# A change to a kernel

A Trainium2 kernel in Tile. Each change is traced through the code before it is run; then its result is given, and at the end why.

## The inputs

From the reference program:

~~~python
D_MODEL = 2048
BATCH = 1
SEQ = 256
DEPTH = 2
N_EVEN = (DEPTH + 1) // 2
N_ODD = DEPTH // 2
A_HEAD_DIM = 64
A_HEADS = D_MODEL // 128
A_KV_HEADS = A_HEADS // 8
A_WIDTH = A_HEADS * A_HEAD_DIM
A_KV_WIDTH = A_KV_HEADS * A_HEAD_DIM
WINDOW = 128
A_BLOCK = 128
ROPE_THETA = 10000.0
B_HEAD_DIM = 128
B_HEADS = (D_MODEL // 2) // B_HEAD_DIM
B_WIDTH = B_HEADS * B_HEAD_DIM
B_CHUNK = 16
LB_FLOOR = 1e-30
C_HEAD_DIM = 128
C_HEADS = D_MODEL // C_HEAD_DIM
C_WIDTH = C_HEADS * C_HEAD_DIM
C_BLOCK = 128
EVEN_SPLITS = [A_WIDTH, A_KV_WIDTH, A_KV_WIDTH, A_WIDTH, B_WIDTH, B_WIDTH, B_WIDTH, B_WIDTH]
EVEN_IN = sum(EVEN_SPLITS)
EVEN_MIX = A_WIDTH + B_WIDTH
ODD_IN = 4 * C_WIDTH
EPS = 1e-6
HEAD_DIM = 128
N_HEADS = D_MODEL // HEAD_DIM
BRANCH_WIDTH = N_HEADS * HEAD_DIM
DSWA_PATTERNS = ((128, 1), (512, 4), (2048, 16))
N_GROUPS = 3
DSWA_QBLOCK = 128
MOBA_BLOCK = 256
MOBA_TOPK = 3
MOBA_QCHUNK = 16
N_MIXERS = 2
N_A = (DEPTH + 1) // 2
N_B = DEPTH // 2
NEG = -1e30
def setup_inputs(seed=0):
    out = dict(first_inputs(seed))
    for name, value in second_inputs(seed + 1).items():
        if name != "x":
            out[name + "_2"] = value
    return out
def setup_inputs(seed=0):
    import zlib
    import numpy as np
    out = dict(_drawn_inputs(seed))
    spreads = {}
    factors = {'ln_even': 4.323,
     'q_norm_a': 8.0,
     'k_norm_a': 8.0,
     'sinks_a': 8.0,
     'g_norm_b': 6.285,
     'ln_odd': 5.235,
     'norm_w_2': 8.0,
     'mod_b_2': 5.685,
     'final_norm_w_2': 2.843}
    for name, (base, spread) in spreads.items():
        noise = np.random.default_rng([zlib.crc32(name.encode()), seed]).standard_normal(out[name].shape)
        drawn = base * np.exp(spread * noise) if base else spread * noise
        out[name] = __import__('jax').numpy.asarray(drawn.astype(out[name].dtype))
    for name, factor in factors.items():
        out[name] = (out[name] * factor).astype(out[name].dtype)
    return out
~~~

## The kernel

This version passes the check below. Parts that the changes do not touch are left out, as marked.

~~~python
from collections import deque
from contextlib import ExitStack
import numpy as np
import concourse.bass as bass
import concourse.tile as tile
from concourse import mybir
from concourse._compat import with_exitstack
F32 = mybir.dt.float32
F32R = mybir.dt.float32r
I32 = mybir.dt.int32
AF = mybir.ActivationFunctionType
ALU = mybir.AluOpType
AX = mybir.AxisListType
D = 2048
NT = 256
NKC = 16
EPS = 1e-6
NEG = -1e30
RAW_B, HI_B, LO_B = 4, 5, 4
PAGE_B, T2_B = 9, 10
C_ID, C_ONE, C_NONE, C_NU, C_LT, C_LE, C_LET, C_GTT, C_COS, C_SIN = (
    0, 128, 256, 384, 512, 640, 768, 896, 1024, 1088)
C_W = 1152
L_W = 1536
def _consts():
    i = np.arange(128)
    cp = np.zeros((128, C_W), np.float32)
    cp[:, C_ID:C_ID + 128] = np.eye(128)
    cp[:, C_ONE:C_ONE + 128] = 1.0
    cp[:, C_NONE:C_NONE + 128] = -1.0
    cp[:, C_NU:C_NU + 128] = -(i[:, None] > i[None, :]).astype(np.float32)
    cp[:, C_LT:C_LT + 128] = i[:, None] < i[None, :]
    cp[:, C_LE:C_LE + 128] = i[None, :] <= i[:, None]
    cp[:, C_LET:C_LET + 128] = i[:, None] <= i[None, :]
    cp[:, C_GTT:C_GTT + 128] = i[:, None] > i[None, :]
    half = 32
    inv = (1.0 / (np.float32(10000.0) ** (np.arange(half, dtype=np.float32) / np.float32(half))))
# ... lines 38 to 45 left out
        same = (i[:, None] // (2 * m)) == (i[None, :] // (2 * m))
# ... lines 47 to 58 left out
    def __init__(self):
        self.hi = [None] * 4
        self.lo = [None] * 4
class Chunk:
    def __init__(self, w, c0, n, mode="x", bm=False, done=None, done_b=None, kind="in"):
        self.w, self.c0, self.n, self.mode, self.bm = w, c0, n, mode, bm
        self.done, self.done_b, self.kind = done, done_b, kind
        self.ps = None
        self.pieces = []
        self.started = set()
class Raw:
    def __init__(self, kind, src, k, n):
        self.kind, self.src, self.k, self.n = kind, src, k, n
        self.t = None
        self.left = 0
class Piece:
    def __init__(self, raw, k0, nk, n, kc0):
        self.raw, self.k0, self.nk, self.n, self.kc0 = raw, k0, nk, n, kc0
        self.hi = self.lo = None
class ModUnit:
    def __init__(self, raw, part, col, kg, j):
        self.raw, self.part, self.col, self.kg, self.j = raw, part, col, kg, j
@with_exitstack
def two_stacks_kernel(ctx: ExitStack, tc: tile.TileContext, A, out, layers="EODM"):
    nc = tc.nc
    V, S, G, PE = nc.vector, nc.scalar, nc.gpsimd, nc.tensor
    P = lambda **k: ctx.enter_context(tc.tile_pool(**k))
    p_c = P(name="c", bufs=1)
    p_act = P(name="act", bufs=12)
    p_raw = P(name="raw", bufs=RAW_B)
    p_hi = P(name="whi", bufs=HI_B)
    p_lo = P(name="wlo", bufs=LO_B)
    p_pg = P(name="pg", bufs=PAGE_B)
    p_t2 = P(name="t2", bufs=T2_B)
    p_sm = P(name="sm", bufs=40)
    p_ps = P(name="ps", bufs=2, space=bass.MemoryType.PSUM)
    p_pb = P(name="pb", bufs=4, space=bass.MemoryType.PSUM)
    p_dr = P(name="dr", bufs=1, space=bass.MemoryType.DRAM)
    def page(n="pg"):
        return p_pg.tile([128, 1024], F32, tag="pg", name=n)
    def t2(n="t2"):
        return p_t2.tile([128, 512], F32, tag="t2", name=n)
    def sm(n="sm"):
        return p_sm.tile([128, 16], F32, tag="sm", name=n)
    def bank(n="bk"):
        return p_pb.tile([128, 512], F32, tag="b", name=n)
    def act32r(n):
        return p_act.tile([128, 4, 256], F32R, tag="a", name=n)
    def mm(o, l, r, start=True, stop=True, **k):
        PE.matmul(o, l, r, start=start, stop=stop, skip_group_check=True, **k)
    def tr(o, i):
        PE.transpose(o, i, ident)
    def act(o, i, f, **k):
        S.activation(o, i, f, **k)
    def tt(o, a, b, op):
        V.tensor_tensor(o, a, b, op=op)
    def ts(o, a, s1, s2, op0, op1=None):
        if op1 is None:
            V.tensor_scalar(o, a, s1, None, op0=op0)
        else:
            V.tensor_scalar(o, a, s1, s2, op0=op0, op1=op1)
    def stt(o, a, s, b, op0, op1):
        V.scalar_tensor_tensor(o, a, s, b, op0=op0, op1=op1)
    MUL, ADD, SUB, MAX, MIN = ALU.mult, ALU.add, ALU.subtract, ALU.max, ALU.min
    x = p_c.tile([128, 2, D], F32, name="x")
    cp = p_c.tile([128, C_W], F32, name="cp")
    mh = p_c.tile([128, 16], F32, name="mh")
    cs = p_c.tile([128, 16], F32, name="cs")
    x1 = p_c.tile([1, 128], F32, name="x1")
    ident = cp[:, C_ID:C_ID + 128]
    ones = cp[:, C_ONE:C_ONE + 128]
    pri, bg = deque(), deque()
    width = [2]
    def adv(g):
        try:
            next(g)
            return True
        except StopIteration:
            return False
    def pump(npri=1):
        for _ in range(npri):
            if pri and not adv(pri[0]):
                pri.popleft()
        for g in list(bg)[:width[0]]:
            if not adv(g):
                bg.remove(g)
    def flush_pri():
        while pri:
            if not adv(pri[0]):
                pri.popleft()
    def flush_until(cond, what):
        n = 0
        while not cond():
            pump()
            n += 1
            assert n < 4000, what
# ... lines 155 to 159 left out
    def dma_ahead(most=RAW_B):
        while raws and live_raw[0] < most:
            r = raws.popleft()
            r.t = p_raw.tile([128, 2048], F32, tag="r", name="raw")
            nc.sync.dma_start(r.t.rearrange("p (k n) -> p k n", n=r.n), r.src)
            live_raw[0] += 1
    def raw_done(r):
        r.left -= 1
        if r.left == 0:
            live_raw[0] -= 1
    def split_hi():
        while hi_ptr and n_hi[0] < HI_B and hi_ptr[0].raw.t is not None:
            p = hi_ptr.popleft()
            p.hi = p_hi.tile([128, 1024], F32R, tag="h", name="whi")
            act(p.hi, p.raw.t[:, p.k0 * p.n:(p.k0 + p.nk) * p.n], AF.Copy)
            n_hi[0] += 1
    def split_lo(maxmod=2):
        nm = 0
        while units:
            u = units[0]
            if u.raw.t is None:
                return
            if isinstance(u, ModUnit):
                if nm >= maxmod:
                    return
                nm += 1
                mod_unit(u)
            else:
                if n_lo[0] >= LO_B or u.hi is None:
                    return
                u.lo = p_lo.tile([128, 1024], F32R, tag="l", name="wlo")
                V.tensor_sub(u.lo, u.raw.t[:, u.k0 * u.n:(u.k0 + u.nk) * u.n], u.hi.bitcast(F32))
                n_lo[0] += 1
            units.popleft()
            raw_done(u.raw)
            dma_ahead()
    def ahead():
        split_hi()
        split_lo()
        dma_ahead()
        split_hi()
    def release(p):
        p.hi = p.lo = None
        n_hi[0] -= 1
        n_lo[0] -= 1
    mod_acc = {}
    mod_cols = {}
    mod_row = {}
    def mod_unit(u):
        key = (u.part, u.col)
        src = u.raw.t[:, u.j * 512:(u.j + 1) * 512]
        kc = u.kg * 4 + u.j
        if kc == 0:
            mod_acc[key] = t2("macc")
            ts(mod_acc[key], src, cs[:, 0:1], None, MUL)
        else:
            stt(mod_acc[key], src, cs[:, kc:kc + 1], mod_acc[key], MUL, ADD)
        if kc == NKC - 1:
            bg.appendleft(mod_fin(key))
    def mod_fin(key):
        part, col = key
        acc = mod_acc.pop(key)
        if col == 0:
            mod_cols[part] = sm("mcol")
        mc = mod_cols[part]
        yield
        yield
        bk = bank("mb")
        for j in range(4):
            mm(bk[:, j:j + 1], acc[:, j * 128:(j + 1) * 128], ones[:, 0:1])
        V.tensor_copy(mc[:, col * 4:col * 4 + 4], bk[:, 0:4])
        yield
        if col == 3:
            yield
            i, p = part
            bk = bank("mr")
            tr(bk[0:16, 0:128], mc[:, 0:16])
            r = t2("mrow")
            G.dma_start(r[0:16, 0:128], A["mod_b_2"][i, p * D:(p + 1) * D].rearrange("(a b) -> a b", b=128))
            if p == 1:
                G.dma_start(r[0:16, 128:256], A["norm_w_2"][i].rearrange("(a b) -> a b", b=128))
            tt(r[0:16, 0:128], r[0:16, 0:128], bk[0:16, 0:128], ADD)
            if p == 1:
                stt(r[0:16, 0:128], r[0:16, 0:128], 1.0, r[0:16, 128:256], ADD, MUL)
            dr = p_dr.tile([D], F32, name=f"mod{i}{p}")
            G.dma_start(dr.rearrange("(a b) -> a b", b=128), r[0:16, 0:128])
            mod_row[part] = dr
    def mod_units(parts):
        us = []
        for part in parts:
            i, p = part
            wv = A["mod_w_2"][i].rearrange("(p k) n -> p k n", k=16)
            for col in range(4):
                for kg in range(4):
                    c0 = p * D + col * 512
                    r = Raw("m", wv[:, kg * 4:kg * 4 + 4, c0:c0 + 512], 4, 512)
                    r.left = 4
                    for j in range(4):
                        us.append(ModUnit(r, part, col, kg, j))
        return us
    def silu_gen(ps, dst, after=None):
        a = dst
        act(a, ps, AF.Abs)
        yield
        act(a, a, AF.Exp, scale=-1.0)
        yield
        act(a, a, AF.Ln, bias=1.0)
        yield
        stt(a, ps, 0.0, a, MIN, SUB)
        yield
        act(a, a, AF.Exp)
        yield
        tt(a, a, ps, MUL)
        if after is not None:
            after()
    def silu2_gen(ps, dst):
        act(dst, ps, AF.Tanh, scale=0.5)
        yield
        stt(dst, dst, 1.0, ps, ADD, MUL)
    class Norm:
# ... lines 280 to 289 left out
        def prefetch(self, c0, n):
            t = t2("sb")
            G.dma_start(t[:, 0:n], self.s_src()[c0:c0 + n].partition_broadcast(128))
            self.sb[c0] = t
        def load_shift(self):
            if self.sh_src is not None:
                self.sh = [page("sh"), page("sh")]
                for k in range(2):
                    G.dma_start(self.sh[k], self.sh_src()[k * 1024:(k + 1) * 1024].partition_broadcast(128))
        def chunk(self, c0, n, bs, last=True):
            if self.ss is None:
                self.ss = sm("ss")
                V.memset(self.ss, 0.0)
            q = c0 // 512
            if self.xs[q] is None:
                self.xs[q] = p_act.tile([128, 2, 512], F32, tag="a", name="xs")
            o = c0 - q * 512
            for b in bs:
                j = t2("junk")
                act(j[:, 0:n], x[:, b, c0:c0 + n], AF.Square,
                    accum_out=self.ss[:, b * 8 + self.idx[b]:b * 8 + self.idx[b] + 1])
                self.idx[b] += 1
            sb = self.sb[c0]
            if len(bs) == 2:
                tt(self.xs[q][:, :, o:o + n], x[:, :, c0:c0 + n],
                   sb[:, None, 0:n].to_broadcast([128, 2, n]), MUL)
            else:
                b = bs[0]
                tt(self.xs[q][:, b, o:o + n], x[:, b, c0:c0 + n], sb[:, 0:n], MUL)
        def rstd(self, b):
            r = sm("rstd")
            V.tensor_reduce(r[:, 0:1], self.ss[:, b * 8:b * 8 + 8], axis=AX.X, op=ADD)
            ts(r[:, 0:1], r[:, 0:1], 1.0 / D, EPS, MUL, ADD)
            G.tensor_tensor(r[:, 1:2], r[:, 0:1], mh[:, 0:1], op=ALU.pow)
            self.r[b] = r[:, 1:2]
        def hq(self, b):
            self.h[b] = [page("h"), page("h")]
            for q in range(4):
                o = self.h[b][q // 2][:, (q % 2) * 512:(q % 2) * 512 + 512]
                if self.sh is not None:
                    stt(o, self.xs[q][:, b, :], self.r[b],
                        self.sh[q // 2][:, (q % 2) * 512:(q % 2) * 512 + 512], MUL, ADD)
                else:
                    ts(o, self.xs[q][:, b, :], self.r[b], None, MUL)
        def T(self, b, q, ht):
            if ht.hi[q] is None:
                ht.hi[q] = act32r("hhi")
                ht.lo[q] = act32r("hlo")
            src = self.h[b][q // 2]
            bk = bank("hT")
            for j in range(4):
                c = (q % 2) * 512 + j * 128
                tr(bk[:, j * 128:(j + 1) * 128], src[:, c:c + 128])
            bv = bk.rearrange("p (k t) -> p k t", k=4)
            hi = ht.hi[q][:, :, b * 128:(b + 1) * 128]
            act(hi, bv, AF.Copy)
            V.tensor_sub(ht.lo[q][:, :, b * 128:(b + 1) * 128], bv, hi.bitcast(F32))
    yt = [Act()]
    def yT_gen(pg, q, gate=None):
        Y = yt[0]
        yield
        while gate is not None and not gate():
            yield
        yield
        yv = pg.rearrange("p (b f) -> p b f", b=2)
        Y.hi[q] = hi = act32r("yhi")
        lo = act32r("ylo")
        for k2 in range(2):
            bk = bank("yT")
            for k in range(2):
                for b in range(2):
                    kc = k2 * 2 + k
                    tr(bk[:, (k * 2 + b) * 128:(k * 2 + b + 1) * 128], yv[:, b, kc * 128:(kc + 1) * 128])
            bv = bk.rearrange("p (k t) -> p k t", k=2)
            act(hi[:, k2 * 2:k2 * 2 + 2, :], bv, AF.Copy)
            V.tensor_sub(lo[:, k2 * 2:k2 * 2 + 2, :], bv, hi[:, k2 * 2:k2 * 2 + 2, :].bitcast(F32))
            yield
        Y.lo[q] = lo
    def v3(ps):
        return ps.rearrange("p (b f) -> p b f", b=2)
    def ev_T(ps, scale, dst):
        t = page("qk")
        act(t, ps, AF.Copy, scale=scale)
        tv = t.rearrange("p (b f) -> p b f", b=2)
        yield
        o = page("qkT")
        for k2 in range(2):
            bk = bank("qkT")
            for k in range(2):
                for b in range(2):
                    hh = k2 * 2 + k
                    tr(bk[:, (k * 2 + b) * 128:(k * 2 + b + 1) * 128], tv[:, b, hh * 128:(hh + 1) * 128])
            if k2 == 0:
                act(o[:, 0:512], bk, AF.Copy)
            else:
                V.tensor_copy(o[:, 512:1024], bk)
            yield
        dst.append(o.rearrange("p (h t) -> p h t", h=4))
    def ev_copy(ps, dst):
        t = page("v")
        act(t, ps, AF.Copy)
        dst.append(t.rearrange("p (b f) -> p b f", b=2))
        yield
    def ev_silu(ps, dst):
        t = page("sg")
        yield from silu_gen(ps, t)
        dst.append(t.rearrange("p (b f) -> p b f", b=2))
    def ev_silu2(ps, dst):
        t = page("sg")
        yield from silu2_gen(ps, t)
        dst.append(t.rearrange("p (b f) -> p b f", b=2))
    def layer_E():
        cl = p_c.tile([128, L_W], F32, tag="cl", name="cl")
        nc.sync.dma_start(cl, A["const_e"])
        W = A["w_in_even"][0]
        tb = p_pg.tile([128, 1024], F32, tag="pg", name="ropetab")
        ms = p_t2.tile([128, 512], F32, tag="t2", name="emisc")
        gn = ms[:, 0:128]
        qw, kw = ms[:, 128:192], ms[:, 192:256]
        sinkb = ms[:, 256:272]
        lb = ms[:, 272:280]
        lbt = ms[:, 280:288]
        colA = ms[:, 288:296]
        colC = ms[:, 296:304]
        colCA = ms[:, 304:312]
        col1 = ms[:, 312:320]
        colk = ms[:, 320:328]
        G.dma_start(qw, A["q_norm_a"][0].partition_broadcast(128))
        G.dma_start(kw, A["k_norm_a"][0].partition_broadcast(128))
        G.dma_start(sinkb, A["sinks_a"][0].partition_broadcast(128))
        G.dma_start(gn, A["g_norm_b"][0].partition_broadcast(128))
        G.dma_start(lbt, A["lower_bounds"][0].rearrange("(h p) -> p h", p=128))
        cos = cp[:, C_COS:C_COS + 64].rearrange("p (b f) -> p b f", b=2)
        sin = cp[:, C_SIN:C_SIN + 64].rearrange("p (b f) -> p b f", b=2)
        tabs = []
        def prepare():
            for k, (w, sc) in enumerate([(qw, 0.125), (kw, 1.0)]):
                Ct = tb[:, k * 256:k * 256 + 128].rearrange("p (b f) -> p b f", b=2)
                St = tb[:, k * 256 + 128:k * 256 + 256].rearrange("p (b f) -> p b f", b=2)
                w1 = w[:, None, 0:32].to_broadcast([128, 2, 32])
                w2 = w[:, None, 32:64].to_broadcast([128, 2, 32])
                stt(Ct[:, :, 0:32], cos, sc, w1, MUL, MUL)
                stt(Ct[:, :, 32:64], cos, sc, w2, MUL, MUL)
                stt(St[:, :, 0:32], sin, -sc, w2, MUL, MUL)
                stt(St[:, :, 32:64], sin, sc, w1, MUL, MUL)
                tabs.append((Ct, St))
            tt(lb, lbt, lbt, SUB)
            act(lb, lb, AF.Exp)
            V.reciprocal(colA, lb)
            tt(lb, lb, colA, MUL)
            tt(lb, lb, lb, SUB)
            ts(col1, lb, -1.0, 1.0, MUL, ADD)
            ts(colA, lb, 1e-30, None, MAX)
            tt(colk, lb, colA, SUB)
            act(colC, col1, AF.Ln)
            act(colA, colA, AF.Ln, scale=float(2.0 ** 60))
            ts(colA, colA, float(60 * np.log(2.0)), None, SUB)
            tt(colCA, colC, colA, SUB)
        st = {}
        def rope(src, H, tab, outp):
            Ct, St = tab
            n = H * 64
# ... lines 452 to 498 left out
        def ev_q(ps, c):
            aqr = page("aqr")
            yield from rope(v3(ps), 8, tabs[0], aqr.rearrange("p (b h d) -> p b h d", b=2, d=64))
            yield
            yield
            qT = page("aqT").rearrange("p (k t) -> p k t", k=4)
            av = aqr.rearrange("p (b f) -> p b f", b=2)
            for b in range(2):
                bk = bank("aqT")
                for k in range(4):
                    tr(bk[:, k * 128:(k + 1) * 128], av[:, b, k * 128:(k + 1) * 128])
                act(qT[:, :, b * 128:(b + 1) * 128], bk.rearrange("p (k t) -> p k t", k=4), AF.Copy)
                yield
            st["q", c] = qT
            st["y", c] = page("ya").rearrange("p (b f) -> p b f", b=2)
            st["ny", c] = 0
            for p in range(4):
                bg.append(pair(c, p))
        def ev_g(ps, c):
            t = page("ag")
            yield from silu_gen(ps, t)
            while st["ny", c] < 4:
                yield
            y = st.pop(("y", c)).rearrange("p b f -> p (b f)")
            tt(y, y, t, MUL)
            bg.appendleft(yT_gen(y, c, gate=late))
# ... lines 525 to 607 left out
        def ev_bq(ps, hf):
            t = page("bq")
            yield from silu_gen(ps, t)
            st["bq", hf] = t
            bg.append(levels(hf))
        def ev_bi(ps, hf):
            t = page("bi")
            act(t, ps, AF.Copy)
            st["bi", hf] = t.rearrange("p (b f) -> p b f", b=2)
            yield
# ... lines 618 to 623 left out
        def levels(hf):
# ... lines 625 to 639 left out
            def expo(l):
                m = 1 << l
                E = page("E")
                act(vw(E, m)[:, :, 1, :], vw(Pp, m)[:, :, 1, :], AF.Exp)
                act(vw(E, m)[:, :, 0, :], vw(Sp, m)[:, :, 0, :], AF.Exp)
                return E
# ... lines 646 to 670 left out
            E = expo(0)
# ... lines 672 to 674 left out
            for l in range(1, 8):
# ... lines 676 to 679 left out
                E = En
# ... lines 681 to 715 left out
            for b in range(2):
                tt(h4(os_[b]), h4(os_[b]), r2[:, b * 4:b * 4 + 4, None].to_broadcast([128, 4, 128]), MUL)
                tt(yv[:, b, :], os_[b], sg[:, b, :], MUL)
            bg.appendleft(yT_gen(y, 2 + hf, gate=None))
            yield
        ch = []
        c = lambda c0, n, f, mode="x", bm=False: ch.append(Chunk(W, c0, n, mode, bm, done=f))
        c(1024, 256, lambda ps: pri.append(ev_kv(ps)), bm=True)
        for k in range(2):
            c(3328 + 512 * k, 512, lambda ps, k=k: pri.append(ev_f(ps, k)), "w")
            c(2304 + 512 * k, 512, lambda ps, k=k: pri.append(ev_bq(ps, k)), "w")
            c(4352 + 512 * k, 512, lambda ps, k=k: pri.append(ev_bi(ps, k)))
            c(5376 + 512 * k, 512, lambda ps, k=k: pri.append(ev_bg(ps, k)))
        for k in range(2):
            c(512 * k, 512, lambda ps, k=k: pri.append(ev_q(ps, k)))
        for k in range(2):
            c(1280 + 512 * k, 512, lambda ps, k=k: pri.append(ev_g(ps, k)))
        return ch, None
    def layer_O():
        W = A["w_in_odd"][0]
        def head(st, h):
            qT, kT, v, sg, y = st["q"][0], st["k"][0], st["v"][0], st["g"], st["y"]
            z = bank("z")
            mm(z[:, 0:256], kT[:, h, 0:128], qT[:, h, :])
            mm(z[:, 256:384], kT[:, h, 128:256], qT[:, h, 128:256])
            a = t2("oa")[:, 0:384]
            z = z[:, 0:384]
            act(a, z, AF.Abs)
            act(a, a, AF.Exp, scale=-1.0)
            act(a, a, AF.Ln, bias=1.0)
            yield
            nl = t2("onl")[:, 0:384]
            ls = t2("ols")[:, 0:384]
            stt(nl, z, 0.0, a, MAX, ADD)
            stt(ls, z, 0.0, a, MIN, SUB)
            dg = lambda t: t.rearrange("p (a b) -> p a b", b=128)[:, 0:3:2, :]
            lt = cp[:, None, C_LT:C_LT + 128].to_broadcast([128, 2, 128])
            tt(dg(nl), dg(nl), lt, MUL)
            yield
            yield
            rc = bank("rc")
            nu, no = cp[:, C_NU:C_NU + 128], cp[:, C_NONE:C_NONE + 128]
            mm(rc[:, 0:256], nu, nl[:, 0:256], stop=False)
            mm(rc[:, 128:256], no, nl[:, 256:384], start=False)
            mm(rc[:, 256:384], nu, nl[:, 256:384], start=False)
            tt(ls, ls, rc[:, 0:384], ADD)
            act(ls, ls, AF.Exp)
            yield
            tt(dg(ls), dg(ls), lt, MUL)
            yield
            yield
            while not st["g"]:
                yield
            o = bank("oO")
            vh = lambda b: v[:, b, h * 128:(h + 1) * 128]
            mm(o[:, 0:128], ls[:, 0:128], vh(0))
            mm(o[:, 128:256], ls[:, 128:256], vh(0), stop=False)
            mm(o[:, 128:256], ls[:, 256:384], vh(1), start=False)
            tt(y[:, :, h * 128:(h + 1) * 128], o[:, 0:256].rearrange("p (b f) -> p b f", b=2),
               st["g"][0][:, :, h * 128:(h + 1) * 128], MUL)
            st["n"] += 1
            if st["n"] == 4:
                bg.appendleft(yT_gen(st["yp"], st["i"], gate=late if st["i"] >= 2 else None))
                st.clear()
            yield
        def start(st):
            st["yp"] = page("yO")
            st["y"] = st["yp"].rearrange("p (b f) -> p b f", b=2)
            for h in range(4):
                bg.append(head(st, h))
        def then(gen, f):
            yield from gen
            f()
        ch = []
        for g in range(4):
            st = {"q": [], "k": [], "v": [], "g": [], "n": 0, "i": g}
            add512(ch, W, g * 512, g == 0,
                   lambda ps, st=st: pri.append(ev_T(ps, 128.0 ** -0.5, st["q"])))
            add512(ch, W, 2048 + g * 512, False, lambda ps, st=st: pri.append(ev_T(ps, 1.0, st["k"])))
            add512(ch, W, 4096 + g * 512, False,
                   lambda ps, st=st: pri.append(then(ev_copy(ps, st["v"]), lambda: start(st))))
            add512(ch, W, 6144 + g * 512, False, lambda ps, st=st: pri.append(ev_silu(ps, st["g"])))
        return ch, None
    def add512(ch, W, c0, first, f):
        if not first:
            ch.append(Chunk(W, c0, 512, "x", False, done=f))
            return
        ch.append(Chunk(W, c0, 256, "x", True, done=lambda ps: None))
        a = ch[-1]
        ch.append(Chunk(W, c0 + 256, 256, "x", False, done=f))
        ch[-1].join = a
    def layer_DM(which):
        W = A["a_w_in_2"][0] if which == "D" else A["b_w_in_2"][0]
        NG = 3 if which == "D" else 1
        cl_h = []
        def setup():
            if which == "D" or "D" not in layers:
                t = p_c.tile([128, L_W], F32, tag="cl", name="cld")
                nc.sync.dma_start(t, A["const_d"])
                cl_h.append(t)
                dm_const[:] = [t]
            else:
                cl_h.append(dm_const[0])
        def head(st, tri, g, h):
            hg = st["i"] * 4 + h
            slope = float(2.0 ** (-8.0 * (hg + 1) / 16))
            qT, kT, v = tri["q"][0], tri["k"][0], tri["v"][0]
            dm = cl_h[0][:, (g if which == "D" else 3) * 384:(g if which == "D" else 3) * 384 + 384]
            sp = bank("s")
            mm(sp[:, 0:128], qT[:, h, 0:128], kT[:, h, 0:128])
            mm(sp[:, 128:384], qT[:, h, 128:256], kT[:, h, :])
            s = t2("sD")
            stt(s[:, 0:384], dm, -slope, sp[:, 0:384], MUL, ADD)
            yield
            m = sm("mD")
            V.tensor_reduce(m[:, 0:1], s[:, 0:128], axis=AX.X, op=MAX, negate=True)
            V.tensor_reduce(m[:, 1:2], s[:, 128:384], axis=AX.X, op=MAX, negate=True)
# ... lines 833 to 841 left out
            if g > 0:
                tt(mo[:, 2:4], mo[:, 2:4], m[:, 4:6], MUL)
                tt(m[:, 2:4], m[:, 2:4], mo[:, 2:4], ADD)
            pb = bank("pT")
            for k in range(3):
                tr(pb[:, k * 128:(k + 1) * 128], s[:, k * 128:(k + 1) * 128])
            pT = t2("pTD")
            act(pT[:, 0:384], pb[:, 0:384], AF.Copy)
            yield
            yield
            last = g == NG - 1
            if last:
                while not st["z"]:
                    yield
            o = bank("oD")
            vh = lambda b: v[:, b, h * 128:(h + 1) * 128]
            mm(o[:, 0:128], pT[:, 0:128], vh(0))
            mm(o[:, 128:256], pT[:, 128:256], vh(0), stop=False)
            mm(o[:, 128:256], pT[:, 256:384], vh(1), start=False)
            orun = st["o"][:, :, h * 128:(h + 1) * 128]
            ov = o[:, 0:256].rearrange("p (b f) -> p b f", b=2)
            if last:
                ts(m[:, 6:8], m[:, 2:4], 2.0, None, MUL)
                V.reciprocal(m[:, 8:10], m[:, 6:8])
            if g == 0 and not last:
                act(orun, ov, AF.Copy)
            elif g > 0:
                for b in range(2):
                    stt(orun[:, b, :], orun[:, b, :], m[:, 4 + b:5 + b], ov[:, b, :], MUL, ADD)
            if last:
                src = ov if NG == 1 else orun
                for b in range(2):
                    stt(orun[:, b, :], src[:, b, :], m[:, 8 + b:9 + b],
                        st["z"][0][:, b, h * 128:(h + 1) * 128], MUL, MUL)
                st["n"] += 1
                if st["n"] == 4:
                    bg.appendleft(yT_gen(st["yp"], st["i"], gate=late if st["i"] >= 2 else None))
                    st.clear()
            else:
                st["m", h] = m
            tri["n"] += 1
            if tri["n"] == 4:
                tri.clear()
            yield
        def start(st, tri, g):
            if g == 0:
                st["yp"] = page("yD")
                st["o"] = st["yp"].rearrange("p (b f) -> p b f", b=2)
            for h in range(4):
                bg.append(head(st, tri, g, h))
        def then(gen, f):
            yield from gen
            f()
        ch = []
        for i in range(4):
            st = {"z": [], "n": 0, "i": i}
            for g in range(NG):
                tri = {"q": [], "k": [], "v": [], "n": 0}
                b0 = g * 3 * D + i * 512
                add512(ch, W, b0, i == 0 and g == 0,
                       lambda ps, tri=tri: pri.append(ev_T(ps, 128.0 ** -0.5, tri["q"])))
                add512(ch, W, b0 + D, False, lambda ps, tri=tri: pri.append(ev_T(ps, 1.0, tri["k"])))
                add512(ch, W, b0 + 2 * D, False,
                       lambda ps, tri=tri, st=st, g=g: pri.append(
                           then(ev_copy(ps, tri["v"]), lambda: start(st, tri, g))))
            add512(ch, W, 3 * NG * D + i * 512, False, lambda ps, st=st: pri.append(ev_silu2(ps, st["z"])))
        return ch, setup
    dm_const = []
    late_flag = [False]
    def late():
        return late_flag[0]
    def out_chunks(w, gate, nxt):
        ch = []
        for c0, n in ((0, 512), (512, 512), (1024, 512), (1536, 256), (1792, 256)):
            bm = c0 == 1792
            def evac(ps, bs, c0=c0, n=n, bm=bm):
                pv = v3(ps)[:, :, 0:n]
                gb = gates.pop(c0) if gate is not None and bs[-1] == 1 else gates.get(c0)
                if gate is not None:
                    if len(bs) == 2:
                        tmp = page("gx").rearrange("p (b f) -> p b f", b=2)[:, :, 0:n]
                        tt(tmp, pv, gb[:, None, 0:n].to_broadcast([128, 2, n]), MUL)
                        yield
# ... lines 925 to 948 left out
                def done_b(ps, b, evac=evac):
                    flush_pri()
                    for _ in evac(ps, [b]):
                        pass
# ... lines 953 to 960 left out
    def store(nn, b):
        ov = out[0].rearrange("(b p) f -> p b f", p=128)
        for q in range(4):
            o = t2("fo")
            ts(o, nn.xs[q][:, b, :], nn.r[b], None, MUL)
            nc.sync.dma_start(ov[:, b, q * 512:(q + 1) * 512], o)
# ... lines 967 to 990 left out
    with tc.manual_schedule():
# ... lines 992 to 994 left out
        def load_x(b):
            for k in range(2):
                nc.sync.dma_start(x[:, b, k * 1024:(k + 1) * 1024], xv[:, b, k * 1024:(k + 1) * 1024])
# ... lines 998 to 1026 left out
        def silu_c():
            G.dma_start(cs, A["c_2"][0].rearrange("(p k) -> p k", k=16))
            yield
            e1, e2 = sm("c1"), sm("c2")
            act(e1, cs, AF.Abs)
            act(e1, e1, AF.Exp, scale=-1.0)
            act(e1, e1, AF.Ln, bias=1.0)
            yield
            stt(e2, cs, 0.0, e1, MIN, SUB)
            act(e2, e2, AF.Exp)
            yield
            tt(cs, cs, e2, MUL)
        norm = norms[0]
        lnr = [page("lnr"), page("lnr")]
        for k in range(2):
            S.dma_start(lnr[k][0:1, :], norm.s_src()[k * 1024:(k + 1) * 1024].unsqueeze(0))
        load_x(0)
        nc.sync.dma_start(cp, A["const_p"])
        dma_ahead(1)
        load_x(1)
        dma_ahead()
        V.memset(x1, 1.0)
        for q in range(4):
            norm.sb[q * 512] = bk = bank("lnb")
            mm(bk, x1, lnr[q // 2][0:1, (q % 2) * 512:(q % 2) * 512 + 512])
        for b in range(2):
            for c0 in range(0, D, 512):
                norm.chunk(c0, 512, [b])
            norm.rstd(b)
            norm.hq(b)
            if b == 0:
                split_hi()
                split_lo()
        norm.sb.clear()
        del lnr
        def mm_step(c, p, bs, act_, kcs=None):
            flush_until(lambda: (split_hi(), split_lo(), dma_ahead(), p.lo is not None)[-1], "split")
            if c.ps is None:
                while len(pri) > 1 and getattr(c, "join", None) is None:
                    pump()
                c.ps = c.join.ps if getattr(c, "join", None) is not None else \
                    p_ps.tile([128, 1024], F32, tag="m", name="ps")
                c.off = 256 if getattr(c, "join", None) is not None else 0
            hi = p.hi.rearrange("p (k n) -> p k n", n=p.n)
            lo = p.lo.rearrange("p (k n) -> p k n", n=p.n)
            for k in range(p.nk):
                kc = p.kc0 + k
                ah, al = act_.hi[kc // 4][:, kc % 4, :], act_.lo[kc // 4][:, kc % 4, :]
                if c.mode == "x":
                    pv = c.ps.rearrange("p (b f) -> p b f", b=2)
                    for b in bs:
                        o = pv[:, b, c.off:c.off + c.n]
                        w = slice(b * 128, (b + 1) * 128)
                        st_ = kc == c.k_first
                        mm(o, ah[:, w], hi[:, k, :], start=st_, stop=False)
                        mm(o, ah[:, w], lo[:, k, :], start=False, stop=False)
                        mm(o, al[:, w], hi[:, k, :], start=False, stop=kc == c.k_last)
                else:
                    pv = c.ps.rearrange("p (f t) -> p f t", f=4)
                    for f in range(4):
                        w = slice(f * 128, (f + 1) * 128)
                        st_ = kc == c.k_first and f % 2 == 0
                        mm(pv[:, f, :], hi[:, k, w], ah, start=st_, stop=False)
                        mm(pv[:, f, :], hi[:, k, w], al, start=False, stop=False)
                        mm(pv[:, f, :], lo[:, k, w], ah, start=False, stop=kc == c.k_last)
        for li, (l, ch, setup, oc, po) in enumerate(plans):
            norm, nxt = norms[li], norms[li + 1]
            width[0] = 3 if l == "E" else 2
            yt[0] = Act()
            late_flag[0] = False
            if setup is not None:
                setup()
            for ci, c in enumerate(ch):
                if c.bm:
                    ht = norm.ht
                    if li == 0:
                        for q in range(3):
                            norm.T(0, q, ht)
                    hooks = {(0, 0): [(0, 3)], (0, 3): [(1, 0)], (1, 0): [(1, 1)], (1, 1): [(1, 2)], (1, 2): [(1, 3)]}
                    for b in range(2):
                        for j, p in enumerate(c.pieces):
                            for tb_, tq in hooks.get((b, j), []):
                                norm.T(tb_, tq, ht)
                            mm_step(c, p, [b], ht)
                            if b == 1:
                                release(p)
                            ahead()
                            pump()
                    norm.h.clear()
                    norm.sh = None
                    norm.xs = None
                else:
                    for j, p in enumerate(c.pieces):
                        mm_step(c, p, [0, 1], ht)
# ... lines 1121 to 1144 left out
            def need(q):
                flush_until(lambda: yt[0].lo[q] is not None, f"y{q}")
# ... lines 1147 to 1187 left out
_INS = ['x', 'ln_even', 'w_in_even', 'q_norm_a', 'k_norm_a', 'sinks_a', 'lower_bounds', 'g_norm_b', 'w_out_even',
        'ln_odd', 'w_in_odd', 'w_out_odd', 'c_2', 'norm_w_2', 'mod_w_2', 'mod_b_2', 'a_w_in_2', 'a_w_out_2',
        'b_w_in_2', 'b_w_out_2', 'final_norm_w_2']
def kernel(**inputs):
# ... lines 1192 to 1197 left out
    src = {n: np.ascontiguousarray(inputs[n]) for n in _INS}
    src["const_p"], src["const_e"], src["const_d"] = _consts()
    for name, a in src.items():
        arrays[f"in_{name}_dram"] = a
        aps[name] = nc.dram_tensor(f"in_{name}_dram", a.shape, _mybir.dt.from_np(a.dtype), kind="ExternalInput").ap()
    o = nc.dram_tensor("out_0_dram", (1, NT, D), F32, kind="ExternalOutput").ap()
# ... lines 1204 to 1208 left out
~~~

## The check

Each version is built for the chip and then run in the instruction-level simulator with its race detector on. The run must end, and the outputs must be finite and agree with the reference within bounds. A version can fail by a data race, a semaphore race, a deadlock, NaN or inf, wrong values, a read of memory that it has not written, or a refusal by the build. The simulator fills memory that was never written with NaN and refuses most reads of bytes that still belong to an earlier tile. Tile gives a tile its slot at its first write; tiles of one tag take their slots in the order in which the code first writes them, while other ready work may be reordered; a deadlock over slots is found when the kernel is built. The race detector takes semaphore waits and drains, with what follows from them, as order. Queue order serves between TensorE's matmuls and transposes, except in the row-tile case below; on another engine it does not order a compute instruction's write after an earlier compute instruction's read, whatever the distance. It also counts as data races, when nothing orders them, two engines on one PSUM bank and 32-partition quadrant, reads included; two matmuls from different row tiles of one tiling mode into one bank and quadrant; and two Pool instructions in which different Q7 cores both read or both write the same 16 partitions, the cores being counted from each operand's start partition. A wait on an engine's compute instruction covers its earlier compute instructions. Most reads of SBUF or PSUM bytes last written under another tensor's name are refused, padding included.

## Change 1, to the kernel above

~~~diff
--- before.py
+++ after.py
@@ -17,7 +17,7 @@
 EPS = 1e-6
 NEG = -1e30
 RAW_B, HI_B, LO_B = 4, 5, 4
-PAGE_B, T2_B = 9, 10
+PAGE_B, T2_B = 10, 10
 C_ID, C_ONE, C_NONE, C_NU, C_LT, C_LE, C_LET, C_GTT, C_COS, C_SIN = (
     0, 128, 256, 384, 512, 640, 768, 896, 1024, 1088)
 C_W = 1152
@@ -96,8 +96,8 @@
     p_dr = P(name="dr", bufs=1, space=bass.MemoryType.DRAM)
     def page(n="pg"):
         return p_pg.tile([128, 1024], F32, tag="pg", name=n)
-    def t2(n="t2"):
-        return p_t2.tile([128, 512], F32, tag="t2", name=n)
+    def t2(n="t2", dt=F32):
+        return p_t2.tile([128, 512], dt, tag="t2", name=n)
     def sm(n="sm"):
         return p_sm.tile([128, 16], F32, tag="sm", name=n)
     def bank(n="bk"):
@@ -125,6 +125,7 @@
     mh = p_c.tile([128, 16], F32, name="mh")
     cs = p_c.tile([128, 16], F32, name="cs")
     x1 = p_c.tile([1, 128], F32, name="x1")
+    cr = p_c.tile([128, 2], F32R, name="cr")
     ident = cp[:, C_ID:C_ID + 128]
     ones = cp[:, C_ONE:C_ONE + 128]
     pri, bg = deque(), deque()
@@ -203,7 +204,6 @@
         n_hi[0] -= 1
         n_lo[0] -= 1
     mod_acc = {}
-    mod_cols = {}
     mod_row = {}
     def mod_unit(u):
         key = (u.part, u.col)
@@ -217,33 +217,32 @@
         if kc == NKC - 1:
             bg.appendleft(mod_fin(key))
     def mod_fin(key):
-        part, col = key
+        (i, p), col = key
         acc = mod_acc.pop(key)
+        c0 = p * D + col * 512
+        r = t2("mrow")
+        G.dma_start(r[0:1, :], A["mod_b_2"][i, c0:c0 + 512].unsqueeze(0))
+        nw = None
+        if p == 1:
+            nw = t2("mnw")
+            G.dma_start(nw[0:1, :], A["norm_w_2"][i, col * 512:(col + 1) * 512].unsqueeze(0))
+        hi, lo = t2("mhi", F32R), t2("mlo", F32R)
+        yield
+        act(hi, acc, AF.Copy)
+        yield
+        V.tensor_sub(lo, acc, hi.bitcast(F32))
+        yield
+        yield
+        bk = bank("mb")
+        mm(bk[0:1, :], cr[:, 0:1], hi, stop=False)
+        mm(bk[0:1, :], cr[:, 0:1], lo, start=False)
+        tt(r[0:1, :], r[0:1, :], bk[0:1, :], ADD)
+        if p == 1:
+            yield
+            stt(r[0:1, :], r[0:1, :], 1.0, nw[0:1, :], ADD, MUL)
         if col == 0:
-            mod_cols[part] = sm("mcol")
-        mc = mod_cols[part]
-        yield
-        yield
-        bk = bank("mb")
-        for j in range(4):
-            mm(bk[:, j:j + 1], acc[:, j * 128:(j + 1) * 128], ones[:, 0:1])
-        V.tensor_copy(mc[:, col * 4:col * 4 + 4], bk[:, 0:4])
-        yield
-        if col == 3:
-            yield
-            i, p = part
-            bk = bank("mr")
-            tr(bk[0:16, 0:128], mc[:, 0:16])
-            r = t2("mrow")
-            G.dma_start(r[0:16, 0:128], A["mod_b_2"][i, p * D:(p + 1) * D].rearrange("(a b) -> a b", b=128))
-            if p == 1:
-                G.dma_start(r[0:16, 128:256], A["norm_w_2"][i].rearrange("(a b) -> a b", b=128))
-            tt(r[0:16, 0:128], r[0:16, 0:128], bk[0:16, 0:128], ADD)
-            if p == 1:
-                stt(r[0:16, 0:128], r[0:16, 0:128], 1.0, r[0:16, 128:256], ADD, MUL)
-            dr = p_dr.tile([D], F32, name=f"mod{i}{p}")
-            G.dma_start(dr.rearrange("(a b) -> a b", b=128), r[0:16, 0:128])
-            mod_row[part] = dr
+            mod_row[i, p] = p_dr.tile([D], F32, name=f"mod{i}{p}")
+        G.dma_start(mod_row[i, p][col * 512:(col + 1) * 512].unsqueeze(0), r[0:1, :])
     def mod_units(parts):
         us = []
         for part in parts:
@@ -365,42 +364,43 @@
             V.tensor_sub(lo[:, k2 * 2:k2 * 2 + 2, :], bv, hi[:, k2 * 2:k2 * 2 + 2, :].bitcast(F32))
             yield
         Y.lo[q] = lo
+    def yS_gen(pg, q, gate=None):
+        Y = yt[0]
+        yield
+        while gate is not None and not gate():
+            yield
+        Y.hi[q] = hi = act32r("yhi")
+        lo = act32r("ylo")
+        src = pg.rearrange("p (k t) -> p k t", k=4)
+        act(hi, src, AF.Copy)
+        yield
+        V.tensor_sub(lo, src, hi.bitcast(F32))
+        Y.lo[q] = lo
     def v3(ps):
         return ps.rearrange("p (b f) -> p b f", b=2)
     def ev_T(ps, scale, dst):
-        t = page("qk")
+        t = page("qkT")
         act(t, ps, AF.Copy, scale=scale)
-        tv = t.rearrange("p (b f) -> p b f", b=2)
-        yield
-        o = page("qkT")
-        for k2 in range(2):
-            bk = bank("qkT")
-            for k in range(2):
-                for b in range(2):
-                    hh = k2 * 2 + k
-                    tr(bk[:, (k * 2 + b) * 128:(k * 2 + b + 1) * 128], tv[:, b, hh * 128:(hh + 1) * 128])
-            if k2 == 0:
-                act(o[:, 0:512], bk, AF.Copy)
-            else:
-                V.tensor_copy(o[:, 512:1024], bk)
-            yield
-        dst.append(o.rearrange("p (h t) -> p h t", h=4))
+        dst.append(t.rearrange("p (h t) -> p h t", h=4))
+        yield
     def ev_copy(ps, dst):
         t = page("v")
         act(t, ps, AF.Copy)
         dst.append(t.rearrange("p (b f) -> p b f", b=2))
         yield
-    def ev_silu(ps, dst):
+    def then(gen, f):
+        yield from gen
+        f()
+    def ev_silu(ps, dst, view):
         t = page("sg")
         yield from silu_gen(ps, t)
-        dst.append(t.rearrange("p (b f) -> p b f", b=2))
-    def ev_silu2(ps, dst):
+        dst.append(t.rearrange(view, h=4))
+    def ev_silu2(ps, dst, view):
         t = page("sg")
         yield from silu2_gen(ps, t)
-        dst.append(t.rearrange("p (b f) -> p b f", b=2))
+        dst.append(view(t))
     def layer_E():
         cl = p_c.tile([128, L_W], F32, tag="cl", name="cl")
-        nc.sync.dma_start(cl, A["const_e"])
         W = A["w_in_even"][0]
         tb = p_pg.tile([128, 1024], F32, tag="pg", name="ropetab")
         ms = p_t2.tile([128, 512], F32, tag="t2", name="emisc")
@@ -414,14 +414,16 @@
         colCA = ms[:, 304:312]
         col1 = ms[:, 312:320]
         colk = ms[:, 320:328]
-        G.dma_start(qw, A["q_norm_a"][0].partition_broadcast(128))
-        G.dma_start(kw, A["k_norm_a"][0].partition_broadcast(128))
-        G.dma_start(sinkb, A["sinks_a"][0].partition_broadcast(128))
-        G.dma_start(gn, A["g_norm_b"][0].partition_broadcast(128))
-        G.dma_start(lbt, A["lower_bounds"][0].rearrange("(h p) -> p h", p=128))
         cos = cp[:, C_COS:C_COS + 64].rearrange("p (b f) -> p b f", b=2)
         sin = cp[:, C_SIN:C_SIN + 64].rearrange("p (b f) -> p b f", b=2)
         tabs = []
+        def load():
+            nc.sync.dma_start(cl, A["const_e"])
+            G.dma_start(qw, A["q_norm_a"][0].partition_broadcast(128))
+            G.dma_start(kw, A["k_norm_a"][0].partition_broadcast(128))
+            G.dma_start(sinkb, A["sinks_a"][0].partition_broadcast(128))
+            G.dma_start(gn, A["g_norm_b"][0].partition_broadcast(128))
+            G.dma_start(lbt, A["lower_bounds"][0].rearrange("(h p) -> p h", p=128))
         def prepare():
             for k, (w, sc) in enumerate([(qw, 0.125), (kw, 1.0)]):
                 Ct = tb[:, k * 256:k * 256 + 128].rearrange("p (b f) -> p b f", b=2)
@@ -730,7 +732,7 @@
             c(512 * k, 512, lambda ps, k=k: pri.append(ev_q(ps, k)))
         for k in range(2):
             c(1280 + 512 * k, 512, lambda ps, k=k: pri.append(ev_g(ps, k)))
-        return ch, None
+        return ch, load
     def layer_O():
         W = A["w_in_odd"][0]
         def head(st, h):
@@ -768,37 +770,32 @@
                 yield
             o = bank("oO")
             vh = lambda b: v[:, b, h * 128:(h + 1) * 128]
-            mm(o[:, 0:128], ls[:, 0:128], vh(0))
-            mm(o[:, 128:256], ls[:, 128:256], vh(0), stop=False)
-            mm(o[:, 128:256], ls[:, 256:384], vh(1), start=False)
-            tt(y[:, :, h * 128:(h + 1) * 128], o[:, 0:256].rearrange("p (b f) -> p b f", b=2),
-               st["g"][0][:, :, h * 128:(h + 1) * 128], MUL)
+            mm(o[:, 0:256], vh(0), ls[:, 0:256], stop=False)
+            mm(o[:, 128:256], vh(1), ls[:, 256:384], start=False)
+            tt(y[:, h, :], o[:, 0:256], st["g"][0][:, h, :], MUL)
             st["n"] += 1
             if st["n"] == 4:
-                bg.appendleft(yT_gen(st["yp"], st["i"], gate=late if st["i"] >= 2 else None))
+                bg.appendleft(yS_gen(st["yp"], st["i"], gate=late if st["i"] >= 2 else None))
                 st.clear()
             yield
         def start(st):
             st["yp"] = page("yO")
-            st["y"] = st["yp"].rearrange("p (b f) -> p b f", b=2)
+            st["y"] = st["yp"].rearrange("p (h t) -> p h t", h=4)
             for h in range(4):
                 bg.append(head(st, h))
-        def then(gen, f):
-            yield from gen
-            f()
         ch = []
         for g in range(4):
             st = {"q": [], "k": [], "v": [], "g": [], "n": 0, "i": g}
-            add512(ch, W, g * 512, g == 0,
-                   lambda ps, st=st: pri.append(ev_T(ps, 128.0 ** -0.5, st["q"])))
-            add512(ch, W, 2048 + g * 512, False, lambda ps, st=st: pri.append(ev_T(ps, 1.0, st["k"])))
-            add512(ch, W, 4096 + g * 512, False,
-                   lambda ps, st=st: pri.append(then(ev_copy(ps, st["v"]), lambda: start(st))))
-            add512(ch, W, 6144 + g * 512, False, lambda ps, st=st: pri.append(ev_silu(ps, st["g"])))
+            add512(ch, W, 4096 + g * 512, g == 0, lambda ps, st=st: pri.append(ev_copy(ps, st["v"])))
+            add512(ch, W, g * 512, False, lambda ps, st=st: pri.append(ev_T(ps, 128.0 ** -0.5, st["q"])), "w")
+            add512(ch, W, 2048 + g * 512, False,
+                   lambda ps, st=st: pri.append(then(ev_T(ps, 1.0, st["k"]), lambda: start(st))), "w")
+            add512(ch, W, 6144 + g * 512, False, lambda ps, st=st: pri.append(ev_silu(ps, st["g"], "p (h t) -> p h t")),
+                   "w")
         return ch, None
-    def add512(ch, W, c0, first, f):
+    def add512(ch, W, c0, first, f, mode="x"):
         if not first:
-            ch.append(Chunk(W, c0, 512, "x", False, done=f))
+            ch.append(Chunk(W, c0, 512, mode, False, done=f))
             return
         ch.append(Chunk(W, c0, 256, "x", True, done=lambda ps: None))
         a = ch[-1]
@@ -807,6 +804,7 @@
     def layer_DM(which):
         W = A["a_w_in_2"][0] if which == "D" else A["b_w_in_2"][0]
         NG = 3 if which == "D" else 1
+        view = lambda a: a.rearrange("p (b f) -> p b f", b=2) if NG == 3 else a.rearrange("p (h t) -> p h t", h=4)
         cl_h = []
         def setup():
             if which == "D" or "D" not in layers:
@@ -842,6 +840,13 @@
             if g > 0:
                 tt(mo[:, 2:4], mo[:, 2:4], m[:, 4:6], MUL)
                 tt(m[:, 2:4], m[:, 2:4], mo[:, 2:4], ADD)
+            if NG == 1:
+                ts(m[:, 6:8], m[:, 2:4], 2.0, None, MUL)
+                V.reciprocal(m[:, 8:10], m[:, 6:8])
+                ts(s[:, 0:128], s[:, 0:128], m[:, 8:9], None, MUL)
+                ts(s[:, 128:384], s[:, 128:384], m[:, 9:10], None, MUL)
+                yield
+                yield
             pb = bank("pT")
             for k in range(3):
                 tr(pb[:, k * 128:(k + 1) * 128], s[:, k * 128:(k + 1) * 128])
@@ -855,6 +860,16 @@
                     yield
             o = bank("oD")
             vh = lambda b: v[:, b, h * 128:(h + 1) * 128]
+            if NG == 1:
+                mm(o[:, 0:256], vh(0), pT[:, 0:256], stop=False)
+                mm(o[:, 128:256], vh(1), pT[:, 256:384], start=False)
+                tt(st["o"][:, h, :], o[:, 0:256], st["z"][0][:, h, :], MUL)
+                st["n"] += 1
+                if st["n"] == 4:
+                    bg.appendleft(yS_gen(st["yp"], st["i"], gate=late if st["i"] >= 2 else None))
+                    st.clear()
+                    tri.clear()
+                return
             mm(o[:, 0:128], pT[:, 0:128], vh(0))
             mm(o[:, 128:256], pT[:, 128:256], vh(0), stop=False)
             mm(o[:, 128:256], pT[:, 256:384], vh(1), start=False)
@@ -863,15 +878,14 @@
             if last:
                 ts(m[:, 6:8], m[:, 2:4], 2.0, None, MUL)
                 V.reciprocal(m[:, 8:10], m[:, 6:8])
-            if g == 0 and not last:
+            if g == 0:
                 act(orun, ov, AF.Copy)
-            elif g > 0:
+            else:
                 for b in range(2):
                     stt(orun[:, b, :], orun[:, b, :], m[:, 4 + b:5 + b], ov[:, b, :], MUL, ADD)
             if last:
-                src = ov if NG == 1 else orun
                 for b in range(2):
-                    stt(orun[:, b, :], src[:, b, :], m[:, 8 + b:9 + b],
+                    stt(orun[:, b, :], orun[:, b, :], m[:, 8 + b:9 + b],
                         st["z"][0][:, b, h * 128:(h + 1) * 128], MUL, MUL)
                 st["n"] += 1
                 if st["n"] == 4:
@@ -886,25 +900,24 @@
         def start(st, tri, g):
             if g == 0:
                 st["yp"] = page("yD")
-                st["o"] = st["yp"].rearrange("p (b f) -> p b f", b=2)
+                st["o"] = view(st["yp"])
             for h in range(4):
                 bg.append(head(st, tri, g, h))
-        def then(gen, f):
-            yield from gen
-            f()
         ch = []
         for i in range(4):
             st = {"z": [], "n": 0, "i": i}
             for g in range(NG):
                 tri = {"q": [], "k": [], "v": [], "n": 0}
                 b0 = g * 3 * D + i * 512
-                add512(ch, W, b0, i == 0 and g == 0,
-                       lambda ps, tri=tri: pri.append(ev_T(ps, 128.0 ** -0.5, tri["q"])))
-                add512(ch, W, b0 + D, False, lambda ps, tri=tri: pri.append(ev_T(ps, 1.0, tri["k"])))
-                add512(ch, W, b0 + 2 * D, False,
+                add512(ch, W, b0 + 2 * D, i == 0 and g == 0,
+                       lambda ps, tri=tri: pri.append(ev_copy(ps, tri["v"])))
+                add512(ch, W, b0, False,
+                       lambda ps, tri=tri: pri.append(ev_T(ps, 128.0 ** -0.5, tri["q"])), "w")
+                add512(ch, W, b0 + D, False,
                        lambda ps, tri=tri, st=st, g=g: pri.append(
-                           then(ev_copy(ps, tri["v"]), lambda: start(st, tri, g))))
-            add512(ch, W, 3 * NG * D + i * 512, False, lambda ps, st=st: pri.append(ev_silu2(ps, st["z"])))
+                           then(ev_T(ps, 1.0, tri["k"]), lambda: start(st, tri, g))), "w")
+            add512(ch, W, 3 * NG * D + i * 512, False, lambda ps, st=st: pri.append(ev_silu2(ps, st["z"], view)),
+                   "x" if NG == 3 else "w")
         return ch, setup
     dm_const = []
     late_flag = [False]
@@ -1040,25 +1053,25 @@
         lnr = [page("lnr"), page("lnr")]
         for k in range(2):
             S.dma_start(lnr[k][0:1, :], norm.s_src()[k * 1024:(k + 1) * 1024].unsqueeze(0))
+        V.memset(x1, 1.0)
         load_x(0)
         nc.sync.dma_start(cp, A["const_p"])
-        dma_ahead(1)
+        dma_ahead(2)
         load_x(1)
         dma_ahead()
-        V.memset(x1, 1.0)
+        act(cr, cp[:, C_ONE:C_ONE + 2], AF.Copy)
+        lnp = p_ps.tile([128, 1024], F32, tag="m", name="lnb")
         for q in range(4):
-            norm.sb[q * 512] = bk = bank("lnb")
+            bk = lnp[:, q * 512:(q + 1) * 512] if q < 2 else bank("lnb")
+            norm.sb[q * 512] = bk
             mm(bk, x1, lnr[q // 2][0:1, (q % 2) * 512:(q % 2) * 512 + 512])
-        for b in range(2):
+        del lnr, bk, lnp
+        def norm_x(b):
             for c0 in range(0, D, 512):
                 norm.chunk(c0, 512, [b])
             norm.rstd(b)
             norm.hq(b)
-            if b == 0:
-                split_hi()
-                split_lo()
-        norm.sb.clear()
-        del lnr
+        norm_x(0)
         def mm_step(c, p, bs, act_, kcs=None):
             flush_until(lambda: (split_hi(), split_lo(), dma_ahead(), p.lo is not None)[-1], "split")
             if c.ps is None:
@@ -1102,6 +1115,9 @@
                     if li == 0:
                         for q in range(3):
                             norm.T(0, q, ht)
+                            ahead()
+                        norm_x(1)
+                        norm.sb.clear()
                     hooks = {(0, 0): [(0, 3)], (0, 3): [(1, 0)], (1, 0): [(1, 1)], (1, 1): [(1, 2)], (1, 2): [(1, 3)]}
                     for b in range(2):
                         for j, p in enumerate(c.pieces):
~~~

### Trace

1. Hunks in order.
 - `PAGE_B` 9 to 10: one more 4096 B slot per partition in tag "pg".
 - `t2` gains a dtype; F32R tiles share tag "t2".
 - `cr` [128,2] F32R added to `p_c`.
 - `mod_cols` goes; `mod_fin` is rewritten as one [1,512] row per column block, using "t2", "b" and the DRAM tile `mod{i}{p}`.
 - `yS_gen` added; `ev_T` loses its transposes; `ev_silu` and `ev_silu2` take a view; `then` moves up.
 - `layer_E` returns `load` as its setup.
 - `layer_O` and the one-group form of `layer_DM` produce transposed output; q and k chunks become mode "w", with v first.
 - Prologue: `lnp` in tag "m", `dma_ahead(2)`, `act(cr, ...)`, `norm_x(1)` moved into the first `bm` chunk.

2. Space, in bytes per partition.
 - `p_c`: x 16384, cp 4608, mh 64, cs 64, x1 512, cr 8, cl 6144; together 27784.
 - act 49152, raw 32768, whi 20480, wlo 16384, pg 40960, t2 20480, sm 2560.
 - The sum is 210568. The Trainium skill's SBUF page puts the usable size near 208 KiB, which is 212992. About 2.4 KB remains, more than padding of the small tiles in `p_c` takes. PSUM is 2 × 2 + 4 × 1 = 8 banks, unchanged.

3. Prologue PSUM: does `lnp` starve the first chunk?
 - q=0,1 write the two banks of `lnp`, one slot of "m". q=2,3 take two "b" slots.
 - `norm.T(0, q, ht)` for q = 0..2 takes "hT" banks from the two that remain. Each is read by `act(hi, bv, AF.Copy)` and `V.tensor_sub` in the same call, so the third reuses the first's slot.
 - The first chunk takes the other "m" slot in `mm_step`, after `norm_x(1)` and `norm.sb.clear()`. The second chunk reuses the slot of `lnp`, whose last reader, the `tt` in `norm.chunk`, is already issued. No cycle forms.

4. Does the delayed `norm_x(1)` come before its readers?
 - `hooks` first calls `T(1, 0)` at (0,3), after `norm_x(1)` has written `self.h[1]`.
 - `xs[q]` half b=1 is written there and read by `hq(1)`. Act slots are 4 xs + 6 for three q, later 8, for 12 in all. The pages are two for h[0] and two for h[1]; lnr's pair was last read by the `lnb` matmuls. It closes.

5. `load` runs in `setup()` before any chunk of E. `cl`, `qw`, `kw`, `sinkb`, `gn` and `lbt` get their DMA writes there. `prepare` reads `qw`, `kw` and `lbt`; its call site is left out, but the chunk callbacks all come after `setup()`.

6. `cr`: `act(cr, cp[:, C_ONE:C_ONE + 2], AF.Copy)` writes both columns after the cp DMA.
 - The reader is `mm(bk[0:1, :], cr[:, 0:1], hi, stop=False)`: stationary [128,1], moving [128,512], both F32R; output one partition, 512 fp32, one full bank.
 - The second matmul adds `lo` with `start=False` onto set bits. hi + lo restores acc in the same split as the weights. The Trainium skill gives no minimum column count for a float32r stationary operand, so a residual build risk stays here.

7. `mod_fin` data flow.
 - `r[0:1, :]` is filled by DMA, and `nw` when p == 1. The add takes one PSUM input. `stt` computes (r + 1) × nw, as the removed code did. Column col*512 matches `c0 = p * D + col * 512`, so the order along the row is direct.
 - The store `mod_row[i, p][col * 512:(col + 1) * 512].unsqueeze(0)` fills 512 floats; four columns fill D = 2048.

8. Could column 1 reach `mod_row[i, p]` before column 0 creates it?
 - A column takes 16 units. A piece calls `split_lo` in `mm_step` and again in `ahead()`, at most 4 units per pump, so columns are at least about 4 pumps apart.
 - Column 0 needs 5 resumptions, or 6 with p == 1. Column 1 arrives in front, but `width[0]` is 2 or 3, so both advance and column 0 ends first.
 - A gated `yT_gen` put between them could stall column 0; that needs a coincidence of a few pumps. Unlikely on these counts.

9. `mod_row` is now set at column 0 instead of at the end. A wait that tests only membership would be looser. The reads of it sit in left-out parts, so this remains open and is not counted as a fault. The reads follow stores in code order once all columns have run.

10. t2 slots, 10 in all.
 - In `mod_fin` with p == 1: acc, r, nw, hi, lo, peak 5; plus one new accumulator, 6.
 - Layer O runs two heads, each holding nl and ls between yields: 4. The peak is at most 10.
 - The moment when a head holds a, nl and ls is 3 + 2, with r, nw when p == 1, hi, lo and a new accumulator: at most 10, since acc is finished after `V.tensor_sub`. It fits. In E, `emisc` holds one, and the uses in `pair` and `levels` are left out. This is the tightest place.

11. Mode "w" for q and k.
 - Output `pv[:, f, :]` = `hi[:, k, w]`.T @ ah, so partition = feature within head f, free = 256 tokens. `ev_T` copies it and views it as (h t): exactly the old `qT[:, h, :]`.
 - Start: `kc == c.k_first and f % 2 == 0`. Bank 0 holds f = 0,1. f=0 clears the bank's bits, f=1 overwrites on clear bits. The PSUM page of the Trainium skill states this idiom for disjoint columns. f=2,3 use bank 1 alike.

12. Output of O.
 - `z` has keys on partitions, so `ls[:, 0:256]` is keys b0 × queries 0..255, and `ls[:, 256:384]` keys b1 × queries b1.
 - `mm(o[:, 0:256], vh(0), ls[:, 0:256], stop=False)` gives [dim, query]; the second adds into 128:256. Both rows are right. The gate is [128, h, 256] through "p (h t) -> p h t" and matches `y[:, h, :]`.
 - `yS_gen` writes [128,4,256] with k = head, the layout that `yT_gen` reaches by transposes. It needs no bank.

13. Order of v, q, k, g.
 - `pri` is first in, first out, so `ev_copy` for v and `ev_T` for q finish before `then(ev_T(...k))` calls `start`. `st["v"][0]` exists. `while not st["g"]` covers the gate.

14. M layer.
 - `ts(s[:, 0:128], ..., m[:, 8:9])` and `m[:, 9:10]` scale per query row by 1/(2·sum); silu2 supplies the factor 2. Then transpose, and `o` is [dim, query]. The sums' lines are partly left out, but the old code used `m[:, 2:4]` the same way.
 - The early `return` comes after `st.clear()` and `tri.clear()` at n = 4. D keeps (b f) views and `yT_gen`.

15. Pages.
 - A group of O needs v, qT, kT, sg, yO = 5. A 512 chunk has 8 pieces, so 32 pumps per group. Heads finish about 25 pumps after k, when the next group holds only v and q: 7 of 10. At the end yO2 is held beside group 3: 6.

16. Weighing. No printed line gives wrong values, an unordered access or an unwritten read. The remaining risks are the t2 count of step 10, the early `mod_row` key of step 9 and the one-column stationary operand of step 6. The riskiest new access is the partial `mod_row` store; `G.dma_start(mod_row[i, p][col * 512:(col + 1) * 512]...)` writes each quarter once. The forecast is a pass, with a slot deadlock as the most likely alternative.

Verdict before the run: it passes the check (chance of passing: 66 in 100).

### Result

The version passed the check.

## Why change 1 passed

A near version deadlocked:

~~~text
DeadlockException: Deadlock detected!
Tile hT_163 (needed by I-164, InstMatmult from kernel.py::110) is waiting for a slot of tag 'b' of pool 'pb' (bufs=4); all of that tag's slots are held by lnb_119, lnb_121, lnb_123, lnb_125.
Tile raw_184 (needed by I-185, InstDMACopy from kernel.py::165) is waiting for a slot of tag 'r' of pool 'raw' (bufs=4); all of that tag's slots are held by raw_108, raw_110, raw_114, raw_116.
If the tiles on a line above must be live at the same time, raise bufs= for their tag or give some of them another tag.
  line 1218, in kernel: with _tile.TileContext(nc) as tc:
~~~

From that version to this one:

~~~diff
--- before.py
+++ after.py
@@ -1061,8 +1061,10 @@
         dma_ahead()
         act(cr, cp[:, C_ONE:C_ONE + 2], AF.Copy)
+        lnp = p_ps.tile([128, 1024], F32, tag="m", name="lnb")
         for q in range(4):
-            norm.sb[q * 512] = bk = bank("lnb")
+            bk = lnp[:, q * 512:(q + 1) * 512] if q < 2 else bank("lnb")
+            norm.sb[q * 512] = bk
             mm(bk, x1, lnr[q // 2][0:1, (q % 2) * 512:(q % 2) * 512 + 512])
-        del lnr, bk
+        del lnr, bk, lnp
         def norm_x(b):
             for c0 in range(0, D, 512):
~~~

The place most exposed is the norm scale rows. The change moves `norm_x(1)` behind the loop `norm.T(0, q, ht)`, and each row in `norm.sb` is still read by the b=1 `tt` in `norm.chunk`. A row's bank therefore stays taken while `T` asks for `bank("hT")`.

In the near version all four rows came from `bank("lnb")`. Tag 'b' has 4 slots, and the message lists them all as held by `lnb_119, lnb_121, lnb_123, lnb_125` while `hT_163` waits. The reader that would free them, `norm_x(1)`, comes later in the code than the waiting transpose. The `raw_184` line is likely a consequence: the splits that free the raw slots through `ahead()` come after the blocked `T`.

Here `bk = lnp[:, q * 512:(q + 1) * 512] if q < 2 else bank("lnb")` puts two rows in one tile of tag "m", so two 'b' slots remain. Each `hT` is read inside its own call, so two suffice. "m" has 2 slots: the first chunk takes the other, after `norm_x(1)`.

The passing kernel also used four `lnb` banks, but both b passes and `norm.sb.clear()` preceded any `T`. The rule, slots given at first write in code order, comes from the check's text; the message is consistent with it.

On a chip. No chip run of this version is shown, and a pass in the simulator leaves that open.

The trace in hindsight. Step 3 decided it: it counted two "b" slots for `lnp`'s remaining rows and two for `hT`, and saw the first chunk take the other "m" slot after `norm_x(1)`. Step 4 closed the moved `norm_x(1)`. 

The result settles the doubts of steps 6, 9 and 10 for this build: the one-column stationary operand, the `mod_row` key and whether 10 t2 slots suffice. It does not show that the peak is 10. Steps 5 and 9 rested partly on left-out lines. Step 8's "Unlikely on these counts" and step 15's "about 25 pumps" were estimates. Step 16 named the `mod_row` store as the riskiest access and a slot deadlock as the likeliest alternative; the near run was such a deadlock, on the `lnb` slots of tag 'b' and not on the t2 slots that step 10 called tightest.

To carry over. When a change moves the last reader of tiles behind code that asks for the same tag, count the slots still held at that point and check that at least one is free or will be freed by earlier code.
